# A change to a kernel

A Trainium2 kernel in raw Bass. Each change is traced through the code before it is run; then its result is given, and at the end why.

## The inputs

From the reference program:

~~~python
D_MODEL = 1024
BATCH = 1
SEQ = 256
DEPTH = 2
GRID_W = 64
HEAD_DIM = 64
ATTN_HEADS = 8
ATTN_KV_HEADS = 2
ATTN_WIDTH = ATTN_HEADS * HEAD_DIM
KV_WIDTH = ATTN_KV_HEADS * HEAD_DIM
HY_HEADS = 4
HY_WIDTH = HY_HEADS * HEAD_DIM
HY_ORDER = 2
FN_GROUPS = 4
FN_WIDTH = FN_GROUPS * HEAD_DIM
D_MIX = ATTN_WIDTH + HY_WIDTH + FN_WIDTH
HY_PROJ = (HY_ORDER + 1) * HY_WIDTH
IN_COLS = ATTN_WIDTH + 2 * KV_WIDTH + HY_PROJ + FN_WIDTH
Q_BLOCK = 128
ROPE_THETA = 10000.0
SHORT_CONV = 3
HY_BANDS = 8
HY_POS_FEATS = 1 + 2 * HY_BANDS
HY_FILTER_WIDTH = 64
HY_FILTERS = HY_ORDER * 2 * HY_WIDTH
HY_FAST_DECAY_PCT = 0.3
HY_SLOW_DECAY_PCT = 1.5
HY_DECAY_TARGET = 1e-2
PEER_KEYS = 128
PEER_EXPERTS = PEER_KEYS * PEER_KEYS
PEER_HEADS = 8
PEER_DK = 256
PEER_TOPK = 16
PEER_TOKEN_BLOCK = 128
EPS = 1e-6
kernel_name = 'hybrid_attn_hyena_fnet_peer_encoder'
_drawn_inputs = setup_inputs
def setup_inputs(seed: int = 0) -> dict:
    key = jax.random.key(seed)
    ks = jax.random.split(key, 32)
    def nrm(k, shape, scale):
        return jax.random.normal(k, shape, jnp.float32) * scale
    def gain(k, shape):
        return 1.0 + 0.02 * jax.random.normal(k, shape, jnp.float32)
    return {
        'x': nrm(ks[0], (BATCH, SEQ, D_MODEL), 1.0),
        'norm1_g': gain(ks[1], (DEPTH, D_MODEL)),
        'w_in': nrm(ks[2], (DEPTH, D_MODEL, IN_COLS), D_MODEL ** -0.5),
        'q_norm_g': gain(ks[3], (DEPTH, HEAD_DIM)),
        'k_norm_g': gain(ks[4], (DEPTH, HEAD_DIM)),
        'hy_conv_w': nrm(ks[5], (DEPTH, SHORT_CONV, HY_PROJ), SHORT_CONV ** -0.5),
        'hy_conv_b': nrm(ks[6], (DEPTH, HY_PROJ), 0.02),
        'hy_w1': nrm(ks[7], (DEPTH, HY_POS_FEATS, HY_FILTER_WIDTH), HY_POS_FEATS ** -0.5),
        'hy_b1': nrm(ks[8], (DEPTH, HY_FILTER_WIDTH), 0.02),
        'hy_freq1': gain(ks[9], (DEPTH, HY_FILTER_WIDTH)),
        'hy_w2': nrm(ks[10], (DEPTH, HY_FILTER_WIDTH, HY_FILTER_WIDTH), HY_FILTER_WIDTH ** -0.5),
        'hy_b2': nrm(ks[11], (DEPTH, HY_FILTER_WIDTH), 0.02),
        'hy_freq2': gain(ks[12], (DEPTH, HY_FILTER_WIDTH)),
        'hy_w3': nrm(ks[13], (DEPTH, HY_FILTER_WIDTH, HY_FILTERS), HY_FILTER_WIDTH ** -0.5),
        'hy_bias': nrm(ks[14], (DEPTH, HY_ORDER, HY_WIDTH), 0.1),
        'fn_w': nrm(ks[15], (DEPTH, FN_GROUPS, HEAD_DIM, HEAD_DIM), HEAD_DIM ** -0.5),
        'fn_b': nrm(ks[16], (DEPTH, FN_WIDTH), 0.02),
        'mix_norm_g': gain(ks[17], (DEPTH, D_MIX)),
        'w_out': nrm(ks[18], (DEPTH, D_MIX, D_MODEL), D_MIX ** -0.5),
        'norm2_g': gain(ks[19], (DEPTH, D_MODEL)),
        'peer_w_query': nrm(ks[20], (DEPTH, D_MODEL, PEER_HEADS * PEER_DK), D_MODEL ** -0.5),
        'peer_sub_keys': nrm(ks[21], (DEPTH, 2, PEER_HEADS, PEER_KEYS, PEER_DK // 2), (PEER_DK // 2) ** -0.5),
        'peer_u': nrm(ks[22], (DEPTH, PEER_EXPERTS, D_MODEL), D_MODEL ** -0.5),
        'peer_v': nrm(ks[23], (DEPTH, PEER_EXPERTS, D_MODEL), PEER_HEADS ** -0.5),
        'final_g': gain(ks[24], (D_MODEL,)),
    }
def setup_inputs(seed=0):
    import zlib
    import numpy as np
    out = dict(_drawn_inputs(seed))
    spreads = {}
    factors = {'hy_freq2': 2.676, 'final_g': 2.815}
    for name, (base, spread) in spreads.items():
        noise = np.random.default_rng([zlib.crc32(name.encode()), seed]).standard_normal(out[name].shape)
        drawn = base * np.exp(spread * noise) if base else spread * noise
        out[name] = __import__('jax').numpy.asarray(drawn.astype(out[name].dtype))
    for name, factor in factors.items():
        out[name] = (out[name] * factor).astype(out[name].dtype)
    return out
~~~

## The kernel

This version passes the check below. Parts that the changes do not touch are left out, as marked.

~~~python
from contextlib import ExitStack
import concourse.bass as bass
from concourse import mybir
ALU = mybir.AluOpType
ACT = mybir.ActivationFunctionType
AX = mybir.AxisListType
F32 = mybir.dt.float32
F32R = mybir.dt.float32r
U32 = mybir.dt.uint32
P = 128
DEPTH = 2
SEQ = 256
D = 1024
TB = SEQ // P
DT = D // P
HEAD = 64
HEADS, KV_HEADS = 8, 2
A_W, KV_W, HY_W, FN_W = 512, 128, 256, 256
# ... lines 19 to 24 left out
EPS = 1e-6
# ... lines 26 to 34 left out
KC = {"ident": 0, "iota": 128, "ones": 256, "cos": 384, "sin": 512, "neg_half": 640, "not_first": 641, "iota16": 642}
# ... lines 36 to 41 left out
DFT, GAIN_QK = 3200, 6272
LOADED_AHEAD = 6912
SINE, FILT, FILT_SQ, F_SUM, F_DIF, F_RN = 6912, 7936, 9984, 12032, 13056, 14080
PROBS, PROBS_T, MIXED_SQ = 6912, 9984, 0
Y_SPEC, PROD = 6912, 9984
SPEC = 14592
ROPE_TAB = 17152
XN = 19712
P_QKV, P_T, FN_U = 21760, 23296, 24844
# ... lines 51 to 56 left out
A0, B0, O0, Q0, U0, V0, TILES = 0, 8, 16, 24, 40, 168, 296
OUT_ORDER = (6, 7, 4, 5, 0, 1, 2, 3)
EARLY = 40
LO_POOL = 2 * (O0 + 8) + 2 * EARLY
LO_DVE = 2 * TILES - LO_POOL
FNET_BANKS, HYENA_BANKS, ATTN_BANKS = ((0, 1), (2, 3)), ((0, 1), (2, 4)), ((5, 6), (7, 3))
# ... lines 63 to 65 left out
        self.sem, self.per_layer = sem, per_layer
def at(signal, layer, count):
    return signal.sem, layer * signal.per_layer + count
def hybrid_encoder(nc, x_in, w_proj, sub_keys, tab_u, tab_v, pvec, pmat, gain_qk, kconst, cfilter,
                   cdft, final_g, out):
    with ExitStack() as ctx:
        def sb(name, shape, dt=F32):
            return ctx.enter_context(nc.sbuf_tensor(name, shape, dt))
        def sig(name, per_layer):
            return Signal(ctx.enter_context(nc.semaphore(name)), per_layer)
        work = sb("work", [P, P, SEQ])
        x = sb("x", [P, TB, D])
        x_hi = sb("x_hi", [P, DT, SEQ], F32R)
        x_lo = sb("x_lo", [P, DT, SEQ], F32R)
# ... lines 80 to 82 left out
        w_hi = sb("w_hi", [P, 2, SEQ], F32R)
        w_lo = sb("w_lo", [P, 2, SEQ], F32R)
# ... lines 85 to 89 left out
        small = sb("small", [P, 128])
        ps = ctx.enter_context(nc.psum_tensor("ps", [P, 8, 512], F32))
# ... lines 92 to 99 left out
        ones = kc[:, KC["ones"]:KC["ones"] + P]
# ... lines 101 to 107 left out
        rinv = small[:, 2:4]
# ... lines 109 to 114 left out
        ms6 = small[:, 76:82]
        r6 = small[:, 82:88]
        ssg = small[:, 88:104]
        ms = small[:, 104:106]
# ... lines 119 to 140 left out
        fn_u = area(FN_U, 512).rearrange("p (k t) -> p k t", k=2)
# ... lines 142 to 158 left out
        mixed_sq = area(MIXED_SQ, 2048).rearrange("p (k t) -> p k t", k=8)
# ... lines 160 to 182 left out
        hi_done = sig("hi_done", 2 * TILES)
        lo_pool = sig("lo_pool", LO_POOL)
        lo_dve = sig("lo_dve", LO_DVE)
        half_used = sig("half_used", 2 * TILES)
# ... lines 187 to 196 left out
        spec_ready = sig("spec_ready", 5)
# ... lines 198 to 205 stand in the diff
        h_lo = sig("h_lo", 16)
# ... lines 207 to 215 left out
        y_spec_done = sig("y_spec_done", 2)
# ... lines 217 to 221 left out
        fn2_done = sig("fn2_done", 1)
# ... lines 223 to 228 left out
        max_done = sig("max_done", 4)
# ... lines 230 to 234 left out
        attn_ready = sig("attn_ready", 4)
# ... lines 236 to 243 stand in the diff
        query_dve = sig("query_dve", 4)
# ... lines 245 to 259 left out
        gates_ready = sig("gates_ready", 64)
# ... lines 261 to 267 stand in the diff
        block = ctx.enter_context(nc.Block())
        def settled(eng):
            eng.drain()
        def half(buf, n, h, width=512):
# ... lines 272 to 277 left out
        LO_V = 2 * (V0 - Q0 - EARLY)
        LO_E = 2 * Q0
        @block.sync
        def _(sp):
# ... lines 282 to 300 left out
            with sp.Fori(0, DEPTH) as l:
# ... lines 302 to 314 left out
                for n in range(16):
                    slot_free(Q0 + n)
# ... lines 317 to 323 stand in the diff
                    slot_free(U0 + n)
# ... lines 325 to 341 left out
                with sp.Fori(12, 32) as i:
                    stream(i, tab_v, lo_dve, LO_V)
# ... lines 344 to 350 stand in the diff
            sp.wait_ge(out_written.sem, 16)
            sp.wait_ge(pv_in.sem, (DEPTH + 1) * 16)
            sp.wait_ge(params_in.sem, (DEPTH + 1) * 48)
            sp.wait_ge(dft_in.sem, (DEPTH + 1) * 16)
            sp.wait_ge(gqk_in.sem, (DEPTH + 1) * 16)
# ... lines 356 to 358 left out
        def _(pe):
            mm, tr = nc.tensor.matmul, nc.tensor.transpose
            pe.wait_ge(const_in.sem, 16)
            with pe.Fori(0, DEPTH) as l:
                def in_halves(n, h):
# ... lines 364 to 382 stand in the diff
                            bank = ps[:, c // 2, (c % 2) * 256:(c % 2) * 256 + 256]
                            col = slice((c % 4) * P, (c % 4 + 1) * P)
                            hi, lo = half(tab_hi, A0 + k, h)[:, col], half(tab_lo, A0 + k, h)[:, col]
                            mm(bank, hi, x_lo[:, k, :], start=(k == 0 and c % 2 == 0), stop=False,
                               skip_group_check=True)
# ... lines 388 to 410 stand in the diff
                    for e in range(2):
                        last = mm(ps[:, 6, :], ones, filt_sq[:, b, :, e, :], start=(b + e == 0), stop=(b + e == 2))
# ... lines 413 to 452 left out
                def hyena_inverse(o):
                    pe.wait_ge(*at(y_spec_done, l, o + 1))
                    for c in range(2):
                        for n, name in enumerate(("icos", "isin")):
                            for f in range(2):
                                last = mm(ps[:, 0, c * 256:(c + 1) * 256], y_spec[:, n, f, c * P:(c + 1) * P],
                                          mat(name)[:, f, :], start=(n + f == 0), stop=(n + f == 2))
                    last.then_inc(y_ready.sem, 1)
# ... lines 461 to 477 left out
                for k in range(DT):
                    for h in range(2):
                        in_halves(B0 + k, h)
                        hi, lo = half(tab_hi, B0 + k, h, 384), half(tab_lo, B0 + k, h, 384)
                        for b in range(TB):
                            tok = slice(b * P, (b + 1) * P)
                            bank = ps[:, 4 + 2 * b + h, 0:384]
# ... lines 485 to 487 left out
                        last.then_inc(half_used.sem, 1)
                    if k == 2:
# ... lines 490 to 502 stand in the diff
                rope4 = rope.rearrange("p (b h d) -> p b h d", b=TB, h=10)
# ... lines 504 to 524 left out
                def attention_transposes(u):
                    pe.wait_ge(*at(probs_done, l, u + 1))
                    for kb in range(TB):
                        for s in range(4):
                            last = tr(ps[:, 4 + 2 * (u % 2) + kb, s * P:(s + 1) * P],
                                      probs[:, u % 2, s, kb * P:(kb + 1) * P], ident)
                    last.then_inc(pT_ready.sem, 1)
                def attention_values(u):
                    pe.wait_ge(*at(pT_act, l, u + 1))
# ... lines 534 to 540 stand in the diff
                    for s in range(4):
                        v_col = A_W + KV_W + (s // 2) * HEAD
                        for kb in range(TB):
                            last = mm(ps[base:base + 64, 3, s * P:(s + 1) * P],
# ... lines 545 to 556 stand in the diff
                        c = OUT_ORDER[n]
                        for h in range(2):
                            in_halves(O0 + n, h)
                            hi, lo = half(tab_hi, O0 + n, h), half(tab_lo, O0 + n, h)
                            for b in range(TB):
                                if n == n0 and h and b and sums_read:
# ... lines 563 to 581 stand in the diff
                attention_values(1)
# ... lines 583 to 602 stand in the diff
                            tile = part * 8 + h * 4 + c
                            bank = ps[:, tile // 2, (tile % 2) * 256:(tile % 2) * 256 + 256]
                            col = slice(c * P, (c + 1) * P)
                            hi, lo = half(tab_hi, Q0 + n, h)[:, col], half(tab_lo, Q0 + n, h)[:, col]
                            mm(bank, hi, x_lo[:, k, :], start=(k == 0 and c % 2 == 0), stop=False,
                               skip_group_check=True)
                            mm(bank, hi, x_hi[:, k, :], start=False, stop=False, skip_group_check=True)
                            last = mm(bank, lo, x_hi[:, k, :], start=False, stop=(k == DT - 1), skip_group_check=True)
# ... lines 611 to 619 stand in the diff
                            last.then_inc(scores_ready.sem, 1)
                pe.wait_ge(*at(scores_dve, l, 2))
                def u_product(i, first, signal, offset):
                    for s in range(4):
# ... lines 624 to 626 left out
                        bank = ps[:, s // 2, (s % 2) * 256:(s % 2) * 256 + 256]
# ... lines 628 to 666 left out
                def v_product(i, first, final):
                    for s in range(4):
# ... lines 669 to 687 stand in the diff
                v_product(31, False, True)
        @block.scalar
        def _(act):
            fn = nc.scalar.activation
            act.wait_ge(x_landed.sem, 16)
            with act.Fori(0, DEPTH) as l:
                def upper(n, h, width=512):
                    if n >= 2:
                        act.wait_ge(*at(half_used, l, 2 * n + h - 3))
                    if h == 0:
                        act.wait_ge(*at(raw_in[n % 4], l, 16 * (n // 4 + 1)))
# ... lines 699 to 704 stand in the diff
                    for k in range(DT):
                        if k % 2 == 0:
# ... lines 707 to 713 stand in the diff
                upper(1, 0)
                upper(1, 1)
                act.wait_ge(*at(pv_in, l, 16))
# ... lines 717 to 733 stand in the diff
                fn(f_rn, ps[:, 6, :], ACT.Sqrt, bias=EPS).then_inc(f_root_done.sem, 1)
                upper(7, 0)
# ... lines 736 to 747 left out
                def exponentials(u):
                    act.wait_ge(*at(max_done, l, u + 1))
                    g = u % 2
                    for s in range(4):
                        last = fn(probs[:, g, s, :],
                                  ps[:, 4 + 2 * g + s // 2, (s % 2) * 256:(s % 2) * 256 + 256], ACT.Exp,
                                  bias=nmx[:, 4 * g + s:4 * g + s + 1], scale=HEAD ** -0.5,
                                  accum_out=rs[:, 4 * g + s:4 * g + s + 1])
                    last.then_inc(exp_done.sem, 1)
                def probs_transposed(u):
                    act.wait_ge(*at(pT_ready, l, u + 1))
                    fn(probs_t[:, u, 0, :, :], ps[:, 4 + 2 * (u % 2), :].rearrange("p (s q) -> p s q", q=P),
                       ACT.Copy).then_inc(pT_act.sem, 1)
# ... lines 761 to 768 left out
                def output_upper(n):
                    upper(O0 + n, 0)
                    upper(O0 + n, 1)
# ... lines 772 to 783 stand in the diff
                        last.then_inc(fn2_done.sem, 1)
                        z_transposed(0)
                for n, cols in enumerate((384, 256, 384, 256)):
                    start = (n // 2) * 640 + (n % 2) * 384
                    act.wait_ge(*at(qkv_done, l, n + 1))
                    fn(rope[:, start:start + cols], p_qkv[:, n // 2, (n % 2) * 384:(n % 2) * 384 + cols],
                       ACT.Square).then_inc(qk_sq.sem, 1)
                output_upper(0)
                z_transposed(1)
                act.wait_ge(*at(fn2_done, l, 1))
# ... lines 794 to 812 stand in the diff
                exponentials(2)
# ... lines 814 to 824 left out
                act.wait_ge(*at(half_used, l, 2 * Q0))
                for b in range(TB):
                    act.wait_ge(*at(out_added, l, 8 + 2 * b + 2))
                    fn(x_lo[:, b * 4:(b + 1) * 4, :], x[:, b, :].rearrange("p (k t) -> p k t", k=4), ACT.Square,
                       accum_out=ss[:, b:b + 1]).then_inc(sq_sum.sem, 1)
# ... lines 830 to 844 stand in the diff
                    act.wait_ge(*at(scores_ready, l, 4 + g + 1))
                    fn(scores[:, 1, 4 * g:4 * g + 4, :], ps[:, 4 + g, :].rearrange("p (k n) -> p k n", k=4),
                       ACT.Copy).then_inc(scores_act.sem, 1)
                def u_upper(i, s):
                    for h in range(2):
                        act.wait_ge(*at(half_used, l, i * 8 + 2 * (U0 + s) + h - 3))
# ... lines 851 to 901 left out
                def v_quad(i):
                    for s in range(4):
                        for h in range(2):
                            act.wait_ge(*at(half_used, l, i * 8 + 2 * (V0 + s) + h - 3))
                            if h == 0:
                                act.wait_ge(*at(raw_in[s], l, i * 16 + 16 * (V0 // 4 + 1)))
                            else:
                                fn(w_hi[:, s % 2, :], work[:, i * 4 + s, :], ACT.Copy).then_inc(whi_done.sem, 1)
                            fn(half(tab_hi, s, h), half(raw, s, h), ACT.Copy).then_inc(hi_done.sem, 1)
# ... lines 911 to 917 stand in the diff
        @block.gpsimd
        def _(pool):
            tt = nc.gpsimd.tensor_tensor
            pool.wait_ge(const_in.sem, 16)
            with pool.Fori(0, DEPTH) as l:
                def inverse_root(n, dst, src, width):
                    pool.wait_ge(*at(mean_sq, l, n))
                    tt(dst, src, neg_half.broadcast_to([P, width]), ALU.pow).then_inc(inv_root.sem, 1)
                def lower(n, h, width=512):
                    if n >= 2:
                        pool.wait_ge(*at(half_used, l, 2 * n + h - 3))
# ... lines 929 to 935 stand in the diff
                    lower(n, 1)
# ... lines 937 to 960 left out
# ... lines 961 to 973 stand in the diff
                            pool.wait_ge(*at(half_used, l, i * 8 + 2 * (U0 + s) + h - 3))
                            pool.wait_ge(*at(hi_done, l, i * 8 + 2 * (U0 + s) + h + 1))
# ... lines 976 to 979 left out
                def scale_hot(i, first=False):
                    for s in range(4):
# ... lines 982 to 985 left out
                        tt(onehot[:, s % 2, 0, :, :], hot_rows[:, s, :, :].bitcast(F32),
                           picks[:, 2, bass.ds(n * 4, 4)].rearrange("p (t a) -> p t a", a=1).broadcast_to([P, 4, P]),
                           ALU.mult).then_inc(hot_scaled.sem, 1)
# ... lines 989 to 1001 stand in the diff
# ... lines 1002 to 1005 left out
# ... lines 1006 to 1012 stand in the diff
                def transposed_lower(gain, done):
                    for k in range(DT):
                        if k % 2 == 0:
                            dve.wait_ge(*at(h_hi, l, done + k + 2))
# ... lines 1017 to 1071 left out
                def hyena_multiply(o):
                    dve.wait_ge(*at(u_spec_ready, l, o + 1))
                    re = ps[:, 1, :].rearrange("p (k c) -> p k c", k=2)
                    im = ps[:, 2, :].rearrange("p (k c) -> p k c", k=2)
                    v.tensor_tensor(prod[:, 0, :, :], re, spec[:, 0:2, o, :], ALU.mult)
                    v.tensor_tensor(prod[:, 1, :, :], im, spec[:, 2:4, o, :], ALU.mult)
                    v.tensor_tensor(prod[:, 2, :, :], re, spec[:, 2:4, o, :], ALU.mult)
                    v.tensor_tensor(prod[:, 3, 0, :], im[:, 0, :], spec[:, 4, o, :], ALU.mult)
                    link(v.tensor_tensor(prod[:, 3, 1, :], im[:, 1, :], spec[:, 1, o, :], ALU.mult))
                    v.tensor_tensor(y_spec[:, 0, :, :], prod[:, 0, :, :], prod[:, 1, :, :], ALU.subtract)
                    v.tensor_tensor(y_spec[:, 1, :, :], prod[:, 2, :, :], prod[:, 3, :, :], ALU.add)\
                        .then_inc(y_spec_done.sem, 1)
                def hyena_gate(o):
                    dve.wait_ge(*at(y_ready, l, o + 1))
                    dve.wait_ge(*at(y_spec_done, l, o + 1))
                    for c in range(2):
                        last = v.scalar_tensor_tensor(prod[:, 0, c, :], conv[:, c, :], par("hb", 2 * o + c),
                                                      ps[:, 0, c * 256:(c + 1) * 256], ALU.mult, ALU.add)
                    link(last)
                    v.tensor_tensor(conv[:, 0:2, :], prod[:, 0, :, :], conv[:, 2 + 2 * o:4 + 2 * o, :], ALU.mult)\
                        .then_inc(hyena_done.sem, 1)
# ... lines 1093 to 1107 left out
                def probs_transposed(u):
                    dve.wait_ge(*at(pT_ready, l, u + 1))
                    v.tensor_copy(probs_t[:, u, 1, :, :],
                                  ps[:, 5 + 2 * (u % 2), :].rearrange("p (s q) -> p s q", q=P))\
                        .then_inc(pT_dve.sem, 1)
                def mixed_lower(n, parts):
                    dve.wait_ge(*at(mix_hi, l, n))
                    for k, tok, src in parts:
                        last = v.scalar_tensor_tensor(x_lo[:, k, tok], src, par("gm", k),
                                                      x_hi[:, k, tok].bitcast(F32), ALU.mult, ALU.subtract)
# ... lines 1118 to 1134 stand in the diff
                    v.tensor_copy(p_qkv[:, n // 2, (n % 2) * 384:(n % 2) * 384 + 384], ps[:, 4 + n, 0:384])\
# ... lines 1136 to 1149 left out
                last.then_inc(qn_done.sem, 1)
# ... lines 1151 to 1157 stand in the diff
                    last = v.tensor_copy(k_twice[:, b, :, :, :],
# ... lines 1159 to 1175 stand in the diff
                softmax_max(3)
# ... lines 1177 to 1189 stand in the diff
                transposed_lower("g2", 8)
                def lower(n, h):
                    dve.wait_ge(*at(half_used, l, 2 * n + h - 3))
                    dve.wait_ge(*at(hi_done, l, 2 * n + h + 1))
# ... lines 1194 to 1297 left out
                with dve.Fori(0, 32) as i:
                    for s in range(4):
                        for h in range(2):
                            dve.wait_ge(*at(half_used, l, i * 8 + 2 * (V0 + s) + h - 3))
                            dve.wait_ge(*at(hi_done, l, i * 8 + 2 * (V0 + s) + h + 1))
                            v.tensor_tensor(half(tab_lo, s, h), half(raw, s, h), half(tab_hi, s, h).bitcast(F32),
                                            ALU.subtract).then_inc(lo_dve.sem, 1)
                            if h == 1:
# ... lines 1306 to 1319 stand in the diff
                                              ALU.mult)
# ... lines 1321 to 1364 left out
    sp = -s.copy()
# ... lines 1366 to 1421 left out
~~~

## The check

Each version is built for the chip and then run in the instruction-level simulator with its race detector on. The run must end, and the outputs must be finite and agree with the reference within bounds. A version can fail by a data race, a semaphore race, a deadlock, NaN or inf, wrong values, a read of memory that it has not written, or a refusal by the build. The simulator fills memory that was never written with NaN and refuses most reads of bytes that still belong to an earlier tile. The race detector takes semaphore waits and drains, with what follows from them, as order. Queue order serves between TensorE's matmuls and transposes, except in the row-tile case below; on another engine it does not order a compute instruction's write after an earlier compute instruction's read, whatever the distance. It also counts as data races, when nothing orders them, two engines on one PSUM bank and 32-partition quadrant, reads included; two matmuls from different row tiles of one tiling mode into one bank and quadrant; and two Pool instructions in which different Q7 cores both read or both write the same 16 partitions, the cores being counted from each operand's start partition. A wait on an engine's compute instruction covers its earlier compute instructions. Most reads of SBUF or PSUM bytes last written under another tensor's name are refused, padding included.

## Change 1, to the kernel above

~~~diff
--- before.py
+++ after.py
@@ -198,8 +198,8 @@
         spec_done = sig("spec_done", 5)
         rope_tab_done = sig("rope_tab_done", 1)
         sq_sum = sig("sq_sum", 4)
-        mean_sq = sig("mean_sq", 5)
-        inv_root = sig("inv_root", 5)
+        mean_sq = sig("mean_sq", 6)
+        inv_root = sig("inv_root", 6)
         xn_done = sig("xn_done", 2 * TB)
         xT_ready = sig("xT_ready", 8)
         h_hi = sig("h_hi", 16)
@@ -236,8 +236,9 @@
         attn_sq = sig("attn_sq", TB)
         mix_hi = sig("mix_hi", 4)
         mix_lo = sig("mix_lo", 4)
+        fnet_sq = sig("fnet_sq", 1)
         hyena_sq = sig("hyena_sq", 1)
-        group_ready = sig("group_ready", 2)
+        group_ready = sig("group_ready", 3)
         out_added = sig("out_added", 12)
         query_ready = sig("query_ready", 8)
         query_act = sig("query_act", 4)
@@ -261,7 +262,8 @@
         weighted = sig("weighted", 64)
         whi_done = sig("whi_done", 128)
         wlo_done = sig("wlo_done", 128)
-        layer_done = sig("layer_done", 1)
+        first_block = sig("first_block", 1)
+        layer_done = sig("layer_done", TB)
         fin = sig("fin", 0)
         fg_in = sig("fg_in", 0)
         out_written = sig("out_written", 0)
@@ -317,7 +319,7 @@
                     if n == 4:
                         sp.wait_ge(*at(hyena_done, l, 2))
                         sp.dma_start(subk, sub_keys[l, :, :]).then_inc(subk_in.sem, 16)
-                    k, c = n // 2, n % 2
+                    c, k = n // 8, n % 8
                     sp.dma_start(raw[:, n % 4, :], w_proj[l, k * P:(k + 1) * P, IN_COLS + (c + 1) * D:IN_COLS + (c + 2) * D])\
                       .then_inc(raw_in[n % 4].sem, 16)
                 for n in range(4):
@@ -344,7 +346,7 @@
                 for k in range(4):
                     sp.wait_ge(*at(lo_dve, l, LO_DVE + 2 * (k - 3)))
                     load_channels(following, k)
-            sp.wait_ge(layer_done.sem, DEPTH + 1)
+            sp.wait_ge(*at(layer_done, DEPTH, TB))
             sp.dma_start(area(8192, D), final_g[:, :]).then_inc(fg_in.sem, 16)
             sp.wait_ge(fin.sem, 1)
             sp.dma_start(out.rearrange("(b p) d -> p b d", p=P), xn).then_inc(out_written.sem, 16)
@@ -364,19 +366,21 @@
                     pe.wait_ge(*at(hi_done, l, 2 * n + h + 1))
                     signal, count = lo_count(n, h)
                     pe.wait_ge(*at(signal, l, count))
-                pe.wait_ge(layer_done.sem, l + 1)
+                pe.wait_ge(*at(layer_done, l, TB))
                 pe.wait_ge(*at(params_in, l, 48))
                 mm(ps[0:64, 0, 0:256], fm[0:17, PM["w1"]:PM["w1"] + 64], fc[0:17, CF["z"]:CF["z"] + 256],
                    start=True, stop=True).then_inc(mlp_ready.sem, 1)
                 def transpose_x(done):
-                    pe.wait_ge(*at(xn_done, l, done))
-                    for k in range(DT):
-                        for b in range(TB):
+                    for b in range(TB):
+                        pe.wait_ge(*at(xn_done, l, done + b + 1))
+                        for k in range(DT):
                             last = tr(ps[:, 4 + k // 2, (k % 2) * 256 + b * P:(k % 2) * 256 + (b + 1) * P],
                                       xn[:, b, k * P:(k + 1) * P], ident)
-                        if k % 2:
-                            last.then_inc(xT_ready.sem, 1)
+                            if b == 1 and k % 2:
+                                last.then_inc(xT_ready.sem, 1)
                 def channels(k):
+                    pe.wait_ge(*at(h_hi, l, k + 1))
+                    pe.wait_ge(*at(h_lo, l, k + 1))
                     for h in range(2):
                         in_halves(A0 + k, h)
                         for c in range(4 * h, 4 * h + 4):
@@ -388,23 +392,22 @@
                             mm(bank, hi, x_hi[:, k, :], start=False, stop=False, skip_group_check=True)
                             last = mm(bank, lo, x_hi[:, k, :], start=False, stop=(k == DT - 1), skip_group_check=True)
                         last.then_inc(half_used.sem, 1)
-                transpose_x(2)
-                pe.wait_ge(*at(h_hi, l, 8))
-                pe.wait_ge(*at(h_lo, l, 8))
+                transpose_x(0)
                 pe.wait_ge(*at(sine_arg, l, 1))
                 channels(0)
+                channels(1)
                 pe.wait_ge(*at(sine_done, l, 1))
                 mm(ps[:, 4, 0:256], fm[0:64, PM["w2"]:PM["w2"] + P], f_h1,
                    start=True, stop=True).then_inc(mlp_ready.sem, 1)
-                channels(1)
                 channels(2)
+                channels(3)
+                pe.wait_ge(*at(h_lo, l, DT))
                 pe.wait_ge(*at(sine_done, l, 2))
                 for b in range(TB):
                     for n in range(2):
                         last = mm(ps[:, (6, 4)[b] + n, :], f_h2[:, b * P:(b + 1) * P],
                                   fm[0:64, PM["w3"] + n * 512:PM["w3"] + (n + 1) * 512], start=True, stop=True)
                     last.then_inc(taps_ready.sem, 1)
-                channels(3)
                 channels(4)
                 pe.wait_ge(*at(filt_sq_done, l, 1))
                 for b in range(TB):
@@ -490,13 +493,13 @@
                         fnet_channels()
                     if k == 4:
                         fnet_positions()
+                    if k == 5:
                         hyena_transposes(0)
-                    if k == 5:
+                    if k == 6:
                         hyena_forward(0)
                 hyena_inverse(0)
                 hyena_transposes(1)
                 hyena_forward(1)
-                hyena_inverse(1)
                 pe.wait_ge(*at(qkv_done, l, 4))
                 pe.wait_ge(*at(qk_sq, l, 4))
                 pe.wait_ge(*at(rope_done, l, 1))
@@ -534,7 +537,7 @@
                     pe.wait_ge(*at(pT_dve, l, u + 1))
                     b, base = u // 2, 64 * (u % 2)
                     if u == 0:
-                        pe.wait_ge(*at(out_added, l, 4))
+                        pe.wait_ge(*at(out_added, l, 1))
                     if u == 2:
                         pe.wait_ge(*at(mix_lo, l, 3))
                         pe.wait_ge(*at(attn_sq, l, 1))
@@ -545,12 +548,11 @@
                                       p_qkv[:, kb, v_col:v_col + HEAD], probs_t[:, u, kb, s, :],
                                       start=(kb == 0), stop=(kb == 1))
                     last.then_inc(attn_ready.sem, 1)
-                def group_sums(groups, bank):
-                    for g, c0, c1 in groups:
-                        for b in range(TB):
-                            for c in range(c0, c1):
-                                last = mm(ps[:, bank, 2 * g + b:2 * g + b + 1], mixed_sq[:, c, b * P:(b + 1) * P],
-                                          ones[:, 0:1], start=(c == c0), stop=(c == c1 - 1))
+                def group_sums(c0, c1, banks):
+                    for b in range(TB):
+                        for c in range(c0, c1):
+                            last = mm(ps[:, banks[1][1], b:b + 1], mixed_sq[:, c, b * P:(b + 1) * P], ones[:, 0:1],
+                                      start=(c == c0), stop=(c == c1 - 1))
                     last.then_inc(group_ready.sem, 1)
                 def output_tiles(n0, n1, banks, sums_read=None):
                     for n in range(n0, n1):
@@ -563,19 +565,22 @@
                                     pe.wait_ge(*at(mean_sq, l, sums_read))
                                 tok = slice(b * P, (b + 1) * P)
                                 bank = ps[:, banks[b][h], :]
-                                mm(bank, x_hi[:, c, tok], lo, start=(n == n0), stop=False)
-                                mm(bank, x_hi[:, c, tok], hi, start=False, stop=False)
-                                last = mm(bank, x_lo[:, c, tok], hi, start=False, stop=(n == n1 - 1))
+                                mm(bank, x_hi[:, c, tok], lo, start=(n in (0, 2, 4)), stop=False,
+                                   skip_group_check=True)
+                                mm(bank, x_hi[:, c, tok], hi, start=False, stop=False, skip_group_check=True)
+                                last = mm(bank, x_lo[:, c, tok], hi, start=False, stop=(n in (1, 3, 7)),
+                                          skip_group_check=True)
                             last.then_inc(half_used.sem, 1)
                 attention_scores(0)
                 attention_scores(1)
-                pe.wait_ge(*at(fn2_done, l, 1))
-                pe.wait_ge(*at(hyena_sq, l, 1))
-                group_sums(((1, 4, 6), (2, 6, 8)), 3)
+                hyena_inverse(1)
+                pe.wait_ge(*at(fnet_sq, l, 1))
+                pe.wait_ge(*at(mix_lo, l, 1))
+                group_sums(6, 8, FNET_BANKS)
+                output_tiles(0, 1, FNET_BANKS, sums_read=3)
+                attention_transposes(0)
                 pe.wait_ge(*at(hyena_done, l, 2))
-                pe.wait_ge(*at(mix_lo, l, 1))
-                output_tiles(0, 2, FNET_BANKS, sums_read=3)
-                attention_transposes(0)
+                output_tiles(1, 2, FNET_BANKS)
                 attention_values(0)
                 attention_scores(2)
                 attention_transposes(1)
@@ -583,20 +588,24 @@
                 attention_scores(3)
                 attention_transposes(2)
                 attention_values(2)
+                pe.wait_ge(*at(hyena_sq, l, 1))
                 pe.wait_ge(*at(mix_lo, l, 2))
-                output_tiles(2, 4, HYENA_BANKS)
+                pe.wait_ge(*at(out_added, l, 4))
+                group_sums(4, 6, HYENA_BANKS)
+                output_tiles(2, 3, HYENA_BANKS, sums_read=4)
                 attention_transposes(3)
                 attention_values(3)
+                output_tiles(3, 4, HYENA_BANKS)
                 pe.wait_ge(*at(attn_sq, l, 2))
                 pe.wait_ge(*at(mix_hi, l, 4))
                 pe.wait_ge(*at(mix_lo, l, 4))
-                group_sums(((0, 0, 4),), 3)
-                output_tiles(4, 8, ATTN_BANKS, sums_read=4)
-                transpose_x(4)
-                pe.wait_ge(*at(h_hi, l, 16))
-                pe.wait_ge(*at(h_lo, l, 16))
+                group_sums(0, 4, ATTN_BANKS)
+                output_tiles(4, 8, ATTN_BANKS, sums_read=5)
+                transpose_x(2)
                 for n in range(16):
-                    k, part = n // 2, n % 2
+                    part, k = n // 8, n % 8
+                    pe.wait_ge(*at(h_hi, l, DT + k + 1))
+                    pe.wait_ge(*at(h_lo, l, DT + (DT if part else k + 1)))
                     for h in range(2):
                         in_halves(Q0 + n, h)
                         for c in range(4):
@@ -611,9 +620,10 @@
                         last.then_inc(half_used.sem, 1)
                 pe.wait_ge(*at(subk_in, l, 16))
                 pe.wait_ge(*at(query_act, l, 4))
-                pe.wait_ge(*at(query_dve, l, 4))
                 for b in range(TB):
                     for c in range(HP):
+                        if b == 0 and c == 8:
+                            pe.wait_ge(*at(query_dve, l, 4))
                         last = mm(ps[:, 4 * b + c // 4, (c % 4) * P:(c % 4 + 1) * P],
                                   query_t[:, c, b * P:(b + 1) * P], subk[:, c, :], start=True, stop=True)
                         if c % 4 == 3:
@@ -669,19 +679,26 @@
                         j = i * 4 + s
                         pe.wait_ge(*at(whi_done, l, j + 1))
                         pe.wait_ge(*at(wlo_done, l, j + 1))
-                        for h in range(2):
-                            pe.wait_ge(*at(hi_done, l, j * 2 + 2 * V0 + h + 1))
-                            pe.wait_ge(*at(lo_dve, l, j * 2 + LO_V + h + 1))
+                        last_tile = final and s == 3
+                        order = [(h, b) for h in range(2) for b in range(TB)]
+                        if last_tile:
+                            order = [(h, b) for b in range(TB) for h in range(2)]
+                        for h, b in order:
+                            if b == 0:
+                                pe.wait_ge(*at(hi_done, l, j * 2 + 2 * V0 + h + 1))
+                                pe.wait_ge(*at(lo_dve, l, j * 2 + LO_V + h + 1))
                             hi, lo = half(tab_hi, s, h), half(tab_lo, s, h)
-                            for b in range(TB):
-                                tok = slice(b * P, (b + 1) * P)
-                                bank = ps[:, 4 + 2 * b + h, :]
-                                mm(bank, w_hi[:, s % 2, tok], lo, start=(first and s == 0), stop=False,
-                                   skip_group_check=True)
-                                mm(bank, w_hi[:, s % 2, tok], hi, start=False, stop=False, skip_group_check=True)
-                                last = mm(bank, w_lo[:, s % 2, tok], hi, start=False, stop=(final and s == 3),
-                                          skip_group_check=True)
-                            last.then_inc(half_used.sem, 1)
+                            tok = slice(b * P, (b + 1) * P)
+                            bank = ps[:, 4 + 2 * b + h, :]
+                            mm(bank, w_hi[:, s % 2, tok], lo, start=(first and s == 0), stop=False,
+                               skip_group_check=True)
+                            mm(bank, w_hi[:, s % 2, tok], hi, start=False, stop=False, skip_group_check=True)
+                            last = mm(bank, w_lo[:, s % 2, tok], hi, start=False, stop=last_tile,
+                                      skip_group_check=True)
+                            if b == 1:
+                                last.then_inc(half_used.sem, 1)
+                            elif last_tile and h == 1:
+                                last.then_inc(first_block.sem, 1)
                 v_product(0, True, False)
                 with pe.Fori(1, 31) as i:
                     v_product(i, False, False)
@@ -699,6 +716,7 @@
                     fn(half(tab_hi, n, h, width), half(raw, n, h, width), ACT.Copy).then_inc(hi_done.sem, 1)
                 def square_sums():
                     for b in range(TB):
+                        act.wait_ge(*at(layer_done, l, b + 1))
                         fn(x_lo[:, b * 4:(b + 1) * 4, :], x[:, b, :].rearrange("p (k t) -> p k t", k=4), ACT.Square,
                            accum_out=ss[:, b:b + 1]).then_inc(sq_sum.sem, 1)
                 def transposed_upper(gain, ready):
@@ -707,7 +725,6 @@
                             act.wait_ge(*at(xT_ready, l, ready + k // 2 + 1))
                         fn(x_hi[:, k, :], ps[:, 4 + k // 2, (k % 2) * 256:(k % 2) * 256 + 256], ACT.Copy,
                            scale=par(gain, k)).then_inc(h_hi.sem, 1)
-                act.wait_ge(layer_done.sem, l + 1)
                 square_sums()
                 upper(0, 0)
                 upper(0, 1)
@@ -717,17 +734,16 @@
                 transposed_upper("g1", 0)
                 act.wait_ge(*at(sine_arg, l, 1))
                 fn(f_h1, arg, ACT.Sin).then_inc(sine_done.sem, 1)
-                upper(2, 0)
-                upper(2, 1)
+                for n in (2, 3):
+                    upper(n, 0)
+                    upper(n, 1)
                 act.wait_ge(*at(sine_arg, l, 2))
                 fn(f_h2, arg, ACT.Sin).then_inc(sine_done.sem, 1)
-                for n in (3, 4):
+                for n in (4, 5):
                     upper(n, 0)
                     upper(n, 1)
                 act.wait_ge(*at(filt_done, l, 2))
                 fn(filt_sq, filt, ACT.Square).then_inc(filt_sq_done.sem, 1)
-                upper(5, 0)
-                upper(5, 1)
                 upper(6, 0)
                 upper(6, 1)
                 act.wait_ge(*at(f_norm_ready, l, 1))
@@ -772,12 +788,12 @@
                 for n in range(10, 16):
                     upper(n, 0, 384)
                     upper(n, 1, 384)
-                    if n == 10:
+                    if n == 12:
                         for b in range(TB):
                             act.wait_ge(*at(fn1_ready, l, b + 1))
                             fn(fn_p[:, b, :, :, :], ps[:, (3, 0)[b], :].rearrange("p (q m c) -> p q m c", q=2, m=2),
                                ACT.Copy).then_inc(fn1_done.sem, 1)
-                    if n == 12:
+                    if n == 14:
                         act.wait_ge(*at(fn2_ready, l, 1))
                         for q in range(2):
                             last = fn(fn_u[:, q, :], ps[:, 3, q * 256:(q + 1) * 256], ACT.Identity, bias=par("fb", q))
@@ -794,19 +810,19 @@
                 for q in range(2):
                     last = fn(x_hi[:, 6 + q, :], fn_u[:, q, :], ACT.Copy, scale=par("gm", 6 + q))
                 last.then_inc(mix_hi.sem, 1)
-                fn(mixed_sq[:, 6:8, :], fn_u, ACT.Square)
+                fn(mixed_sq[:, 6:8, :], fn_u, ACT.Square).then_inc(fnet_sq.sem, 1)
                 output_upper(1)
                 for g in range(3):
                     dst = (q_t[:, 0:2, :], q_t[:, 2:4, :], k_t)[g]
                     act.wait_ge(*at(qkT_ready, l, g + 1))
                     fn(dst, ps[:, 4 + g, :].rearrange("p (k t) -> p k t", k=2), ACT.Copy).then_inc(qkT_done.sem, 1)
+                exponentials(0)
+                exponentials(1)
                 act.wait_ge(*at(hyena_done, l, 2))
                 fn(mixed_sq[:, 4:6, :], conv[:, 0:2, :], ACT.Square).then_inc(hyena_sq.sem, 1)
                 for q in range(2):
                     last = fn(x_hi[:, 4 + q, :], conv[:, q, :], ACT.Copy, scale=par("gm", 4 + q))
                 last.then_inc(mix_hi.sem, 1)
-                exponentials(0)
-                exponentials(1)
                 probs_transposed(0)
                 output_upper(2)
                 probs_transposed(1)
@@ -830,15 +846,15 @@
                 upper(Q0 + 1, 0)
                 upper(Q0 + 1, 1)
                 transposed_upper("g2", 4)
-                for n in range(Q0 + 2, U0):
+                for n in range(Q0 + 2, Q0 + 10):
                     upper(n, 0)
                     upper(n, 1)
-                upper(U0, 0)
-                upper(U0, 1)
-                act.wait_ge(*at(half_used, l, 2 * U0))
                 for g in range(4):
                     fn(query_t[:, 2 * g:2 * g + 2, :], ps[:, g, :].rearrange("p (k t) -> p k t", k=2),
                        ACT.Copy).then_inc(query_act.sem, 1)
+                for n in range(Q0 + 10, U0 + 1):
+                    upper(n, 0)
+                    upper(n, 1)
                 upper(U0 + 1, 0)
                 upper(U0 + 1, 1)
                 for g in range(4):
@@ -911,7 +927,7 @@
                 act.wait_ge(*at(weighted, l, 64))
                 with act.Fori(0, 32) as i:
                     v_quad(i)
-            act.wait_ge(layer_done.sem, DEPTH + 1)
+            act.wait_ge(*at(layer_done, DEPTH, TB))
             for b in range(TB):
                 fn(x_lo[:, b * 4:(b + 1) * 4, :], x[:, b, :].rearrange("p (k t) -> p k t", k=4), ACT.Square,
                    accum_out=ss[:, b:b + 1]).then_inc(sq_sum.sem, 1)
@@ -929,7 +945,7 @@
                     pool.wait_ge(*at(hi_done, l, 2 * n + h + 1))
                     tt(half(tab_lo, n, h, width), half(raw, n, h, width), half(tab_hi, n, h, width).bitcast(F32),
                        ALU.subtract).then_inc(lo_pool.sem, 1)
-                pool.wait_ge(layer_done.sem, l + 1)
+                pool.wait_ge(*at(layer_done, l, TB))
                 inverse_root(1, rinv, ms, 2)
                 for n in range(A0, B0):
                     lower(n, 0)
@@ -961,13 +977,15 @@
                 for n in range(O0, O0 + 2):
                     lower(n, 0)
                     lower(n, 1)
-                inverse_root(3, r6[:, 2:6], ms6[:, 2:6], 4)
+                inverse_root(3, r6[:, 4:6], ms6[:, 4:6], 2)
                 for n in range(O0 + 2, Q0):
+                    if n == O0 + 4:
+                        inverse_root(4, r6[:, 2:4], ms6[:, 2:4], 2)
                     if n == O0 + 6:
-                        inverse_root(4, r6[:, 0:2], ms6[:, 0:2], 2)
+                        inverse_root(5, r6[:, 0:2], ms6[:, 0:2], 2)
                     lower(n, 0)
                     lower(n, 1)
-                inverse_root(5, rinv, ms, 2)
+                inverse_root(6, rinv, ms, 2)
                 def u_lower(i):
                     for s in range(4):
                         for h in range(2):
@@ -989,13 +1007,14 @@
                 scale_hot(0, True)
                 with pool.Fori(1, 16) as i:
                     scale_hot(i)
-            pool.wait_ge(mean_sq.sem, DEPTH * 5 + 1)
+            pool.wait_ge(mean_sq.sem, DEPTH * 6 + 1)
             tt(rinv, ms, neg_half.broadcast_to([P, 2]), ALU.pow).then_inc(inv_root.sem, 1)
         @block.vector
         def _(dve):
             v = nc.vector
             dve.wait_ge(x_landed.sem, 16)
-            v.memset(small[:, 127:128], 0.0).then_inc(layer_done.sem, 1)
+            for b in range(TB):
+                v.memset(small[:, 126 + b:127 + b], 0.0).then_inc(layer_done.sem, 1)
             dve.wait_ge(const_in.sem, 16)
             with dve.Fori(0, DEPTH) as l:
                 count = [0]
@@ -1006,7 +1025,7 @@
                 def norm_scale(n):
                     dve.wait_ge(*at(sq_sum, l, 2 * n + 2))
                     v.tensor_scalar(ms, ss, 1.0 / D, EPS, ALU.mult, ALU.add).then_inc(mean_sq.sem, 1)
-                    dve.wait_ge(*at(inv_root, l, (1, 5)[n]))
+                    dve.wait_ge(*at(inv_root, l, (1, 6)[n]))
                     for b in range(TB):
                         v.tensor_scalar(xn[:, b, :], x[:, b, :], rinv[:, b:b + 1], None, ALU.mult)\
                             .then_inc(xn_done.sem, 1)
@@ -1118,17 +1137,19 @@
                     last.then_inc(mix_lo.sem, 1)
                 def attention_lower(n, b):
                     mixed_lower(n, [(k, slice(b * P, (b + 1) * P), ps[:, 3, k * P:(k + 1) * P]) for k in range(4)])
-                def group_mean(n, g0, g1, width, bank):
+                def group_mean(n, g, width, banks):
                     dve.wait_ge(*at(group_ready, l, n))
-                    v.tensor_scalar(ms6[:, 2 * g0:2 * g1], ps[:, bank, 2 * g0:2 * g1], 1.0 / width, EPS, ALU.mult,
+                    v.tensor_scalar(ms6[:, 2 * g:2 * g + 2], ps[:, banks[1][1], 0:2], 1.0 / width, EPS, ALU.mult,
                                     ALU.add).then_inc(mean_sq.sem, 1)
-                def add_group(n, g, banks):
+                def add_group(n, g, banks, order=((0, 0), (0, 1), (1, 0), (1, 1))):
                     dve.wait_ge(*at(half_used, l, 2 * (O0 + (2, 4, 8)[n])))
-                    for b in range(TB):
-                        for h in range(2):
-                            v.scalar_tensor_tensor(x[:, b, h * 512:(h + 1) * 512], ps[:, banks[b][h], :],
-                                                   r6[:, 2 * g + b:2 * g + b + 1], x[:, b, h * 512:(h + 1) * 512],
-                                                   ALU.mult, ALU.add).then_inc(out_added.sem, 1)
+                    dve.wait_ge(*at(inv_root, l, 3 + n))
+                    if n:
+                        dve.wait_ge(*at(out_added, l, 4 * n))
+                    for b, h in order:
+                        v.scalar_tensor_tensor(x[:, b, h * 512:(h + 1) * 512], ps[:, banks[b][h], :],
+                                               r6[:, 2 * g + b:2 * g + b + 1], x[:, b, h * 512:(h + 1) * 512],
+                                               ALU.mult, ALU.add).then_inc(out_added.sem, 1)
                 hyena_multiply(0)
                 dve.wait_ge(*at(half_used, l, 2 * (B0 + DT)))
                 for n in range(4):
@@ -1151,7 +1172,6 @@
                 dve.wait_ge(*at(qn_done, l, 1))
                 dve.wait_ge(*at(rope_tab_done, l, 1))
                 link(v.tensor_tensor(rope3, qn3, cos_g, ALU.mult))
-                hyena_multiply(1)
                 dve.wait_ge(*at(rot_done, l, 1))
                 link(v.tensor_tensor(rope, rope, rot, ALU.add))
                 for b in range(TB):
@@ -1159,17 +1179,17 @@
                                          rope3[:, b, 512:640].rearrange("p (g a d) -> p g a d", g=2, a=1)
                                          .broadcast_to([P, 2, 2, HEAD]))
                 last.then_inc(rope_done.sem, 1)
-                hyena_gate(1)
                 mixed_lower(1, [(6 + q, slice(0, SEQ), fn_u[:, q, :]) for q in range(2)])
+                hyena_multiply(1)
                 softmax_max(0)
                 softmax_max(1)
-                group_mean(1, 1, 3, HY_W, 3)
+                hyena_gate(1)
+                group_mean(1, 2, FN_W, FNET_BANKS)
                 softmax_scale(0)
-                dve.wait_ge(*at(inv_root, l, 3))
-                add_group(0, 2, FNET_BANKS)
                 softmax_scale(1)
+                probs_transposed(0)
+                add_group(0, 2, FNET_BANKS, ((1, 1), (0, 0), (0, 1), (1, 0)))
                 mixed_lower(2, [(4 + q, slice(0, SEQ), conv[:, q, :]) for q in range(2)])
-                probs_transposed(0)
                 softmax_max(2)
                 probs_transposed(1)
                 attention_lower(3, 0)
@@ -1177,13 +1197,11 @@
                 softmax_scale(2)
                 probs_transposed(2)
                 softmax_scale(3)
-                dve.wait_ge(*at(out_added, l, 4))
-                add_group(1, 1, HYENA_BANKS)
+                group_mean(2, 1, HY_W, HYENA_BANKS)
                 probs_transposed(3)
                 attention_lower(4, 1)
-                group_mean(2, 0, 1, A_W, 3)
-                dve.wait_ge(*at(inv_root, l, 4))
-                dve.wait_ge(*at(out_added, l, 8))
+                add_group(1, 1, HYENA_BANKS)
+                group_mean(3, 0, A_W, ATTN_BANKS)
                 add_group(2, 0, ATTN_BANKS)
                 dve.wait_ge(*at(out_added, l, 12))
                 norm_scale(1)
@@ -1306,14 +1324,17 @@
                                 dve.wait_ge(*at(whi_done, l, i * 4 + s + 1))
                                 v.tensor_tensor(w_lo[:, s % 2, :], work[:, i * 4 + s, :],
                                                 w_hi[:, s % 2, :].bitcast(F32), ALU.subtract).then_inc(wlo_done.sem, 1)
-                dve.wait_ge(*at(half_used, l, 2 * TILES))
-                v.tensor_tensor(x[:, :, :].rearrange("p b d -> p (b d)"), ps[:, 4:8, :].rearrange("p k n -> p (k n)"),
-                                x[:, :, :].rearrange("p b d -> p (b d)"), ALU.add).then_inc(layer_done.sem, 1)
+                dve.wait_ge(*at(first_block, l, 1))
+                for b in range(TB):
+                    if b == 1:
+                        dve.wait_ge(*at(half_used, l, 2 * TILES))
+                    v.tensor_tensor(x[:, b, :], ps[:, 4 + 2 * b:6 + 2 * b, :].rearrange("p k n -> p (k n)"), x[:, b, :],
+                                    ALU.add).then_inc(layer_done.sem, 1)
                 assert count[0] == dve_step.per_layer, f"dve_step counts {count[0]} per layer"
-                dve.wait_ge(*at(layer_done, l, 2))
+                dve.wait_ge(*at(layer_done, l, 2 * TB))
             dve.wait_ge(sq_sum.sem, DEPTH * 4 + 2)
             v.tensor_scalar(ms, ss, 1.0 / D, EPS, ALU.mult, ALU.add).then_inc(mean_sq.sem, 1)
-            dve.wait_ge(inv_root.sem, DEPTH * 5 + 1)
+            dve.wait_ge(inv_root.sem, DEPTH * 6 + 1)
             dve.wait_ge(fg_in.sem, 16)
             for b in range(TB):
                 last = v.scalar_tensor_tensor(xn[:, b, :], x[:, b, :], rinv[:, b:b + 1], area(8192, D), ALU.mult,
~~~

### Trace

1. The hunks, in order.
   - Signals: `mean_sq` and `inv_root` go from 5 to 6 per layer, `group_ready` from 2 to 3. `fnet_sq` and `first_block` are new. `layer_done` becomes `TB` per layer.
   - sync: query weights load as `c, k = n // 8, n % 8`, and the final wait uses `at(layer_done, DEPTH, TB)`.
   - PE head: `transpose_x` goes block by block, `channels(k)` waits per k on `h_hi`/`h_lo`, and the filter matmuls move between channels.
   - PE middle: hyena stages shift by one k, and `hyena_inverse(1)` (bank 0) moves after the attention scores.
   - PE output: `group_sums` is per group in `banks[1][1]`; `output_tiles` is split 0-1, 1-2, 2-3, 3-4, 4-8; the `hyena_done` wait moves.
   - PE query and tail: part-major query, a later `query_dve` wait, the last V tile reordered with `first_block`.
   - Scalar: per-block `layer_done`, uppers moved, `fnet_sq` incremented, exponentials before the hyena squares, `query_act` copies earlier.
   - Pool: inverse roots 3, 4, 5 and 6.
   - Vector: two memsets, `group_mean` per group, `add_group` with its own waits and order, `hyena_multiply(1)` and `hyena_gate(1)` later, final add per block.

2. `layer_done` counts. Two memsets give 2, and each layer adds 2. `at(layer_done, 0, TB)` = 2, `at(layer_done, 1, TB)` = 4, `at(layer_done, DEPTH, TB)` = 6. Vector's end-of-layer wait is `at(layer_done, l, 2 * TB)` = 4 for l=0. `square_sums` waits 1 then 2 at l=0, 3 then 4 at l=1. All of these can be met. Columns 126 and 127 lie inside `small` [P,128].

3. `transpose_x`. For b=0 it waits `xn_done` done+1, for b=1 done+2; increments come at b=1, odd k, so 4 per call and 8 per layer. The calls use 0 and 2, matching `2 * TB`. Does the filter matmul into bank 4 hit an unread transpose? `mm(ps[:, 4, 0:256]...)` follows `channels(1)`, which waited `h_hi` 2 and `h_lo` 2; bank 4 holds only k=0 and k=1. Banks 4 to 7 for w3 follow `h_lo` at DT. Closed.

4. Query. Part 0 fills tiles 0-7, banks 0-3, while `transpose_x(2)` results sit in banks 4-7. Part 1 writes banks 4-7 after `h_lo` at 2·DT. Scalar's early copies read banks 0-3 after `upper(Q0 + 9, 1)`, which waits `half_used` at 2(Q0+9)+1-3 = 2(Q0+8): all of part 0. The scores for b=0, c<8 write banks 0 and 1 and read `query_t` 0-7, covered by `query_act` 4. Closed.

5. The mean/root chain. `mean_sq`: 1 is norm 1, 3, 4 and 5 are the groups, 6 is norm 2; the line that makes 2 is left out, but the old numbering also gave the first group 3. Could Pool's `inverse_root(4)` before `lower(O0 + 4)` block itself? It needs `group_mean(2)`, which needs PE `group_sums(4, 6)`, which precedes `output_tiles(2, 3)` and needs only earlier tiles. `inverse_root(5)` before O0+6 needs `group_sums(0, 4)`, ahead of tile 4. No cycle.

6. Accumulation flags. `start=(n in (0, 2, 4))` with `stop` at 1, 3, 7 matches groups 0-1, 2-3, 4-7. The sums sit in bank 3 (FNET), bank 4 (HYENA), bank 3 (ATTN), at columns 0 and 1. The Trainium skill's PSUM page says `first_mm` clears bits and not data, so column 0 survives column 1's start. The tile that overwrites the sum is at h=1, b=1, and waits for `mean_sq` first. Closed for the sum bank.

7. Now the moved hyena inverse. `hyena_inverse(1)` writes `ps[:, 0, c * 256:(c + 1) * 256]` for c=0,1, so all of bank 0, then increments `y_ready` to 2. Vector's `hyena_gate(1)` waits `y_ready` 2 and reads `ps[:, 0, c * 256:(c + 1) * 256]` twice, then increments `hyena_done`. Who writes bank 0 next? PE runs `group_sums(6, 8, FNET_BANKS)` and then `output_tiles(0, 1, FNET_BANKS, sums_read=3)`. `FNET_BANKS` is ((0, 1), (2, 3)), so the first trip n=0, h=0, b=0 writes `ps[:, banks[0][0], :]` = bank 0, 512 columns, all partitions, with `start=True`.

8. Which waits stand between? The before code had `pe.wait_ge(*at(hyena_done, l, 2))` ahead of all FNET tiles; now it stands after `attention_transposes(0)`, ahead only of `output_tiles(1, 2)`. The remaining waits are tested in turn.
   - `fnet_sq` 1: a Scalar increment from `fn_u`, earlier than `hyena_done` on Scalar.
   - `mix_lo` 1: Vector's `mixed_lower(1, ...)`, which stands before `hyena_multiply(1)`, hence before the gate; it covers only earlier Vector work.
   - `in_halves(O0, 0)`: `hi_done` from Scalar's `output_upper(0)`, ahead of the hyena squares, and `lo_count` leading to Pool's `lower(O0, 0)`, which waits `hi_done` and `half_used` in the printed body. Pool's `inverse_root(3)` comes after O0+1's lowers, so it brings no gate order.
   - `mean_sq` 3: comes from `group_mean(1)`, which does follow `hyena_gate(1)` on Vector, but the condition is `n == n0 and h and b`, so it is reached only for the fourth bank visit, h=1, b=1. Trip h=0, b=0 has already issued, and h=1, b=0 too.

   No path reaches bank 0's write from the gate's reads.

9. Could the gate always be done by time? PE passes from `y_ready` straight to four tiny sum matmuls and tile 0, with its other waits normally satisfied early. Vector must complete both bank 0 reads after the same `y_ready`. Even if timing favoured it, the detector needs a semaphore or drain. The pair is TensorE write against VectorE read on bank 0, all four quadrants.

10. The rest, briefly. `hyena_multiply(1)` reads banks 1 and 2, and `hyena_inverse(1)` waits `y_spec_done` 2, so tile 0's writes to banks 1 and 2 are ordered. `first_block` fires after b=0's h=1 in the last tile; Vector's b=0 add then reads banks 4-5 while PE writes 6-7: distinct banks. `add_group` waits `half_used`, `inv_root` 3+n and earlier `out_added`. Attention values 0 write bank 3 after `out_added` 1, whose first add is (1,1) = bank 3. These are ordered.

11. Forecast: every schedule leaves the PE write of bank 0 in output tile 0 unordered against `hyena_gate(1)`'s reads of the hyena inverse. Wrong hyena values could follow too, but the unordered pair is met first. No deadlock stands ahead of it in the printed lines. A data race is expected.

Verdict before the run: it fails with a data race (chance of passing: 4 in 100).

### Result

The version failed with a data race.

~~~text
RaceCondition: Single-core race (core 0)
WRITE(work) without proper synchronization with prior op READ(work) which is PE instruction #391, but this WRITE is only synchronized with PE instructions through #386.
Prior Instruction I-1456 :  PE Matmult wait:S[y_spec_done]>=R[PE_tmp_774] out=[dt.float32@ps_set:[[4096, 128], [1, 256]]] in=[dt.float32@work_set+4224:[[32768, 128], [1, 256]], dt.float32@work_set+6912:[[32768, 128], [1, 128]]] start_tensor_calc=True stop_tensor_calc=False tile_size=(128, 128) tile_position=(0, 0) 
Current Instruction I-3821 : ACT Activation wait:S[max_done]>=R[Activation_tmp_3764] out=[dt.float32@work_set+6912:[[32768, 128], [1, 256]], dt.float32@small_set+60:[[128, 128], [1, 1]]] in=[dt.float32@ps_set+2048:[[4096, 128], [1, 256]], dt.float32@small_set+52:[[128, 128], [1, 1]], 0.125, 0] func=ActivationFunctionType.Exp 
~~~

## Trying a fix

The current line is Scalar's `exponentials(0)` writing `probs` at work+6912. The prior line is the first matmul of `hyena_inverse(1)`, PE #391, reading `y_spec`, also at 6912. Slot 0 of `probs` spans 6912-7936, all 1024 columns of `y_spec`. `hyena_inverse(1)` now stands behind `attention_scores(1)` and `hyena_gate(1)` behind `softmax_max(0)`, so `max_done` proves only the earlier scores (PE known through #386). The exponentials also moved ahead of `hyena_done`. A repair that keeps the shared offset needs the inverse's completion before slot 0 is written. `y_ready` 2 on Scalar gives it and keeps both moves; slot 1 begins at 7936.

Steps 7-8 found a second unordered reuse: tile 0 overwrites bank 0 while `hyena_gate(1)` may read it. The `hyena_done` wait must precede that tile.

~~~diff
--- before.py
+++ after.py
@@ -578,7 +578,7 @@
                 pe.wait_ge(*at(mix_lo, l, 1))
                 group_sums(6, 8, FNET_BANKS)
+                pe.wait_ge(*at(hyena_done, l, 2))
                 output_tiles(0, 1, FNET_BANKS, sums_read=3)
                 attention_transposes(0)
-                pe.wait_ge(*at(hyena_done, l, 2))
                 output_tiles(1, 2, FNET_BANKS)
                 attention_values(0)
@@ -817,4 +817,5 @@
                     act.wait_ge(*at(qkT_ready, l, g + 1))
                     fn(dst, ps[:, 4 + g, :].rearrange("p (k t) -> p k t", k=2), ACT.Copy).then_inc(qkT_done.sem, 1)
+                act.wait_ge(*at(y_ready, l, 2))
                 exponentials(0)
                 exponentials(1)
~~~

The last inverse matmul raises `y_ready` to 2, so the exponentials follow every `y_spec` read; `hyena_done` 2 orders tile 0 behind the gate's bank 0 reads. Neither wait closes a cycle: the gate needs the first two score maxima and `y_ready`, not an exponential or an output tile. No count changes. The remaining risk is a later fault hidden so far, such as Scalar's left-out order around `exponentials(3)` against `mean_sq` 4, or an unseen buffer overlap. Chance of passing: 71 in 100.

The patched version passed the check.

The run confirms that the two waits together pass; neither hunk was tested alone, and the patched version was not run on a chip. By the code both cure. The patch gives up two overlaps: Scalar's exponentials with the second inverse, and output tile 0 with `hyena_gate(1)`. "must precede that tile" is too strong: waiting there for `mean_sq` 3, raised after the gate, would also order the bank 0 reads.

## Why change 1 failed

The check's rule decides the first fault: a write needs a wait or drain after another engine's read. In the old kernel PE ran `hyena_inverse(1)` ahead of the scores, Vector ran `hyena_gate(1)` ahead of `softmax_max(0)`, and Scalar's `hyena_done` 2 stood before `exponentials(0)`. Any one of these gave the order, so the move of `hyena_inverse(1)` alone did not set the fault off; the change removed all three. The architecture overview page calls unsynchronised access a real hazard, so a chip could also read probabilities as spectrum (not run).

For bank 0 the check orders two engines by bank and quadrant, as the PSUM page advises; PE's `hyena_done` 2 before tile 0 gave that order.

The trace in hindsight. It reached the outcome by another cause. Steps 7 and 8 decided it: PE overwriting bank 0 before `hyena_gate(1)` reads it. On the printed lines that second fault stands, but the message does not name it, and no run isolates it. The patched version removes it by placing the `hyena_done` wait before `output_tiles(0, 1, ...)`.

Step 11 is false in "the unordered pair is met first": the reported pair lies in `work`, not in bank 0. Step 1 listed "exponentials before the hyena squares", yet no later step tested it, so the shared offset was missed. Step 8 rests partly on the left-out `lo_count` and on Pool's left-out lines 937 to 960.

To carry over. When a change moves a reader, a writer or a wait such as `hyena_done`, list every buffer that the old order protected, SBUF offsets reused under another name included, and check each later writer on every engine.
